# A change to a kernel

A Trainium2 kernel in raw Bass. Each change is traced through the code before it is run; then its result is given, and at the end why.

## The inputs

From the reference program:

~~~python
D_MODEL = 1024
BATCH = 1
SEQ = 2048
DEPTH = 1
DEC_BATCH = 8
DEC_SEQ = 4
PAST_LEN = 2048
PAGE_SIZE = 128
W_GROUP = D_MODEL // 4
D_MIX = 4 * W_GROUP
N_HEADS = 4
HEAD_DIM = W_GROUP // N_HEADS
N_IN_COLS = 9 * W_GROUP
CONV_A = 4
CONV_B = 3
RGLRU_C = 8.0
POOL_WINDOWS = (2, 4, 8, 16)
POOL_BUF = max(POOL_WINDOWS) - 1
POOL_GROUP = W_GROUP // len(POOL_WINDOWS)
D_FF = 4 * D_MODEL
Q_BLOCK = 128
SB_BIAS_INIT = -7.0
ALPHA = (2.0 * DEPTH) ** 0.25
BETA = (8.0 * DEPTH) ** -0.25
LN_EPS = 1e-5
kernel_name = "hybrid_parallel_heads_decode_step"
~~~

The reference program's inputs, by name, type and shape:

~~~text
x_prompt: float32 [1, 2048, 1024]
x_sample: float32 [8, 4, 1024]
cache_k: float32 [1, 160, 128, 4, 64]
cache_v: float32 [1, 160, 128, 4, 64]
state_rglru_h: float32 [1, 8, 256]
state_conv_a: float32 [1, 8, 3, 256]
state_conv_b: float32 [1, 8, 2, 256]
state_pool: float32 [1, 8, 15, 256]
page_table: int32 [8, 16]
ln_in_g: float32 [1024]
ln_in_b: float32 [1024]
w_in: float32 [1, 1024, 2304]
conv_a_w: float32 [1, 4, 256]
conv_a_b: float32 [1, 256]
lru_wa: float32 [1, 4, 64, 64]
lru_ba: float32 [1, 256]
lru_wx: float32 [1, 4, 64, 64]
lru_bx: float32 [1, 256]
lru_lambda: float32 [1, 256]
conv_b_w: float32 [1, 3, 256]
sb_bias: float32 [1, 4]
pool_w: float32 [1, 4, 64, 64]
pool_scale: float32 [1, 256]
w_out: float32 [1, 1024, 1024]
ln1_g: float32 [1, 1024]
ln1_b: float32 [1, 1024]
w_ff1: float32 [1, 1024, 4096]
w_ff2: float32 [1, 4096, 1024]
ln2_g: float32 [1, 1024]
ln2_b: float32 [1, 1024]
~~~

## The kernel

This version passes the check below. Parts that the changes do not touch are left out, as marked.

~~~python
from contextlib import ExitStack, contextmanager
import numpy as np
import concourse.bass as bass
from concourse import mybir
F32 = mybir.dt.float32
F32R = mybir.dt.float32r
I32 = mybir.dt.int32
ACT = mybir.ActivationFunctionType
ALU = mybir.AluOpType
P = 128
D = 1024
KT = D // P
SEQ = 2048
DECB, DECT = 8, 4
SMP = DECB * DECT
# ... lines 16 to 36 left out
NH = 4
# ... lines 38 to 72 left out
def base_of(b):
    return PRE + STEPS_B * b
def step_at(n):
    if n < KT:
        return "out", 0, 0, n
    if n < PRE:
        return "late", 0, 0, n - KT
    b, r = divmod(n - PRE, STEPS_B)
# ... lines 81 to 101 left out
STEPS_B = FT + FT + KT
PRE = KT + 2
N_STEPS = PRE + NB * STEPS_B - KT
CH = SEQ // CHW
SETS = [(c, h, a) for c in range(CH) for h in range(NH) for a in range(c, -1, -1)]
N_SETS, N_UNITS = len(SETS), 4 * len(SETS)
FIRST = [SETS.index((c, h, c)) for c in range(CH) for h in range(NH)]
FINAL = [SETS.index((c, h, 0)) for c in range(CH) for h in range(NH)]
# ... lines 110 to 116 left out
ROWS2 = (1, 2, 4, 6)
# ... lines 118 to 143 left out
K_AT, V_AT = 10, 33
# ... lines 145 to 160 left out
def last_bank(half, m):
    if half == 0:
        return (N_P + N_STEPS - 3 + m) % 3
# ... lines 164 to 168 left out
def build(nc, x_all, w_all, pvec, lnp, rows2, gates_a, gates_x, poolw, sbh, sbr, masks, ident_d, ck, cv, ptab,
          st_h, st_a, st_b, st_p, y_out, kv_out, so_out):
    ctx = ExitStack()
    with ctx:
        def sb(name, shape, dt=F32, stack=ctx):
            return stack.enter_context(nc.sbuf_tensor(name, shape, dt))
# ... lines 175 to 177 left out
        x1_d = nc.dram_tensor("x1_scratch", (KT, P, TOK), F32, kind="Internal").ap()
        vt_d = nc.dram_tensor("v_scratch", (CH, 2, P, 2, 4 * P), F32, kind="Internal").ap()
        y_d = nc.dram_tensor("mixed_scratch", (KT, P, TOK), F32, kind="Internal").ap()
        PS = ctx.enter_context(nc.psum_tensor("PS", [P, 8, 512], F32))
        ident = sb("ident", [P, P])
        raw = sb("w_raw", [P, 2, KT * P])
        wh = sb("w_hi", [P, 2, KT * P], F32R)
        wl = sb("w_lo", [P, 2, KT * P], F32R)
        pv = sb("pv", [P, 2, NPV])
        ln_gb = sb("ln_gb", [P, 4, KT])
        mask = sb("mask", [P, DECT + 32])
        hs = sb("hs", [P, 2, DECB])
        bias_h = sb("bias_h", [P, NH + 1])
        nbias_h = sb("nbias_h", [P, NH + 1])
        bn = sb("bn", [P, 4, 2, 6])
        mv = sb("mv", [P, 4, 2])
        var = sb("var", [P, 4])
        std = sb("std", [P, 4])
        rstd = sb("rstd", [P, 4])
        nmr = sb("nmr", [P, 4])
        gsel = sb("gsel", [P, 2, 3, P])
        lam = sb("lam", [P, 2, 8])
        so = sb("so", [P, 2, SO_N])
        bmask = sb("bmask", [P, DECB, DECT])
        with ExitStack() as e1:
            xlate = sb("x_late", [P, NB - 2, 2, KT, BLK], F32R, e1)
            stage = sb("stage", [P, STG, BLK], F32, e1)
            xearly = sb("x_early", [P, 2, 2, KT, BLK], F32R, e1)
            with ExitStack() as f:
                whp = [sb("w_hi_2", [P, KT * P], F32R, f)]
                wlp = [sb("w_lo_2", [P, KT * P], F32R, f)]
                whp.append(sb("w_hi_3", [P, KT * P], F32R, f))
                wlp.append(sb("w_lo_3", [P, KT * P], F32R, f))
                rows_a = sb("rows_a", [P, NR, D], F32, f)
                xf = sb("x_full", [P, 4, BLK], F32, f)
            with ExitStack() as f:
# ... lines 214 to 240 left out
        def x_full(b, k, n=1):
            t = xf2 if b < NB - 1 and k >= 4 else xf
            return t[:, k % 4:k % 4 + n, :] if n > 1 else t[:, k % 4, :]
        def x_rows(b):
            return rows_b if b % 2 else rows_a
        def wp_hi(p):
            if p >= NC_IN:
                return w_hi(p - NC_IN)
            return wh[:, p_slot(p), :] if p_slot(p) < 2 else whp[p_slot(p) - 2][:, :]
        def wp_lo(p):
            if p >= NC_IN:
                return w_lo(p - NC_IN)
            return wl[:, p_slot(p), :] if p_slot(p) < 2 else wlp[p_slot(p) - 2][:, :]
        with ExitStack() as e:
            ah = sb("a_hi", [P, KT, BLK], F32R, e)
# ... lines 256 to 261 stand in the diff
            ptb = sb("ptb", [1, DECB * NPG], I32, e)
            sb("behind_ptb", [P, 2 * BLK - P], F32, e)
            with ExitStack() as e4:
                khl = sb("k_hi_lo", [P, 2, 2, CHW], F32R, e4)
                vmk = sb("v_made", [P, 2, 4, P], F32R, e4)
                vhl = sb("v_hi_lo", [P, 4, P], F32R, e4)
                qs = sb("q_hi_lo", [P, 2, CHW], F32R, e4)
                nP = sb("n_prompt", [P, 5, CHW + 1], F32, e4)
                sP = sb("s_prompt", [P, 3, CHW], F32, e4)
                wth = sb("wT_hi", [P, 4, CHW], F32R, e4)
                wtl = sb("wT_lo", [P, 4, CHW], F32R, e4)
            with ExitStack() as e4:
                ghl = sb("pages_hi_lo", [P, 2, 2, 4 * 2 * P], F32R, e4)
                sS = sb("s_sample", [P, PAST + SMP], F32, e4)
                kqs = sb("qkv_sample", [P, 6, SMP], F32, e4)
                knw = sb("k_new_hi_lo", [P, 2, 2, SMP], F32R, e4)
# ... lines 278 to 337 left out
        s_qn = sem("q_new_split")
        s_qw, s_kn, s_nm = sem("q_windows_made"), sem("k_new_split"), sem("new_masked")
# ... lines 340 to 368 left out
        def place_free(eng, other, b, k):
# ... lines 370 to 376 left out
            elif b:
# ... lines 378 to 401 left out
            def op(self, ins):
                self.up(ins)
                self.sync()
# ... lines 405 to 414 left out
        def _(sp):
# ... lines 416 to 440 left out
            const(ident[:, :], ident_d)
# ... lines 442 to 452 left out
            const(bias_h[:, 0:NH], sbh)
            const(bias_h[:, NH:NH + 1], sbr)
# ... lines 455 to 487 left out
            def load_q(w):
                c, h = divmod(w, NH)
# ... lines 490 to 522 left out
            def attention(tau):
# ... lines 524 to 531 left out
                if tau % 4 == 2 and (tau + 6) // 4 in FIRST:
                    load_q(FIRST.index((tau + 6) // 4))
                if tau % 4 == 3 and (tau - 7) // 4 in FINAL:
                    w = FINAL.index((tau - 7) // 4)
                    c, h = divmod(w, NH)
# ... lines 537 to 562 left out
            def sample_inputs():
                sp.wait_ge(s_yc_st, 16 * CH * NH)
                sp.wait_ge(s_pt, 16)
                for c in range(2):
                    for n, src in enumerate((proj_d[AT[Q, c]], kv_out[c], kv_out[2 + c])):
                        sp.dma_start(kqs[:, 2 * n + c, :], src[:, SEQ:TOK]).then_inc(s_kqs, 16)
# ... lines 569 to 604 left out
            for n in range(N_STEPS):
                b, r = divmod(n - PRE, STEPS_B)
                if b == 3:
# ... lines 608 to 610 left out
                    for u in range(RING, SUNITS, 2):
                        if r == (K_AT + (u - RING) // 2 if u < 32 + RING else V_AT + (u - 36) // 2):
# ... lines 613 to 617 left out
                if n + 4 < N_STEPS:
# ... lines 619 to 621 left out
                if n < PRE:
                    continue
                if b >= 1 and r - 1 in ROWS2:
                    store_row(b - 1, ROWS2.index(r - 1))
# ... lines 626 to 646 left out
        def _(pe):
            def turn_back(b, k):
# ... lines 649 to 653 left out
                for j in range(NR):
                    ins = pe.transpose(PS[:, 4 + k % 4, j * ROW:(j + 1) * ROW], x_rows(b)[0:ROW, j, k * P:(k + 1) * P],
                                       ident[0:ROW, 0:ROW])
# ... lines 657 to 701 left out
            def scores(t):
                v, i, w, top = unit(t)
                if i == 0:
                    pe.wait_ge(s_klo, v + 1)
                    if v in FIRST:
                        pe.wait_ge(s_qlo, FIRST.index(v) + 1)
# ... lines 708 to 710 left out
                q = qs[:, (c * NH + h) % 2, i * P:(i + 1) * P]
                pe.matmul(PS[:, 6, 0:w], q, khl[:, v % 2, 0, 0:w], start=True, stop=False)
                pe.matmul(PS[:, 6, 0:w], q, khl[:, v % 2, 1, 0:w], start=False, stop=True).then_inc(s_z, 1)
            def turn(t):
# ... lines 715 to 718 left out
                for j in range(w // P):
                    ins = pe.transpose(PS[:, 5 + 2 * (t % 2), j * P:(j + 1) * P], sP[:, t % 3, j * P:(j + 1) * P], ident[:, :])
                ins.then_inc(s_tr, 1)
            def turn_v(m):
# ... lines 723 to 725 left out
                for j in range(4):
                    ins = pe.transpose(PS[:, 4, j * P:(j + 1) * P], vmk[:, 0, j, :].bitcast(F32), ident[:, :])
                ins.then_inc(s_vtr, 1)
            def weigh(v):
# ... lines 730 to 732 left out
                if v in FIRST and v:
                    pe.wait_ge(s_yc, FIRST.index(v))
# ... lines 735 to 741 left out
                    scores(tau)
                if 2 <= tau < N_UNITS + 2:
                    turn(tau - 2)
                if tau in V_AT_SLOT:
                    turn_v(V_AT_SLOT[tau])
                if tau % 4 == 2 and 0 <= (tau - 6) // 4 < N_SETS:
                    weigh((tau - 6) // 4)
            def attention_paused(done):
                pe.wait_ge(s_sn, min(done, N_UNITS))
                pe.wait_ge(s_wtl, min(done - 2, N_UNITS))
                pe.wait_ge(s_vlo, v_tiles_done(done))
            def q_window(b, hp):
                return qw[:, (2 * b + hp) * P:(2 * b + hp + 1) * P]
            def sample_new():
                pe.wait_ge(s_kqs, 96)
# ... lines 757 to 763 stand in the diff
                for hp in range(2):
                    for qpart, kpart in ((0, 0), (1, 0), (0, 1), (1, 1)):
                        ins = pe.matmul(PS[:, 3, 0:SMP], qn[:, qpart, hp, :], knw[:, kpart, hp, :],
                                        start=(hp == 0 and qpart == 0 and kpart == 0), stop=(hp == 1 and qpart == 1 and kpart == 1))
                ins.then_inc(s_zd, 1)
            def sample_turn(u):
                pe.wait_ge(s_pg[u % RING], 64 * (u // RING + 1))
                if u < 2:
                    pe.wait_ge(s_vnl, 1)
                else:
                    pe.wait_ge(s_glo, u - 1)
                for hp in range(2):
                    for g in range(4):
                        ins = pe.transpose(PS[:, 4 + 2 * (u % 2) + hp, g * P:(g + 1) * P],
                                           pg[:, u % RING, g * 2 * P + hp * P:g * 2 * P + (hp + 1) * P], ident[:, :])
                ins.then_inc(s_ktr, 1)
# ... lines 780 to 785 stand in the diff
                    for part in range(2):
                        ins = pe.matmul(PS[:, 3, :], q_window(b, hp), ghl[:, u % 2, part, hp * CHW:(hp + 1) * CHW],
                                        start=(u % 4 == 0 and hp == 0 and part == 0), stop=(u % 4 == 3 and hp == 1 and part == 1))
                ins.then_inc(s_used, 1)
            def sample_w_turn(k):
                pe.wait_ge(s_ws, k + 1)
                if k >= 2:
                    pe.wait_ge(s_wsl, k - 1)
                else:
                    pe.wait_ge(s_glo, 32)
                if k == 0:
                    pe.transpose(PS[0:SMP, 5, 0:P], sS[:, PAST:PAST + SMP], ident[:, :])
                for j in range(4):
                    t = 4 * (3 - k) + j
                    ins = pe.transpose(PS[:, 4 + 2 * (k % 2), j * P:(j + 1) * P], sS[:, t * P:(t + 1) * P], ident[:, :])
                ins.then_inc(s_wsT, 1)
            def sample_values(m):
# ... lines 803 to 809 left out
                    pe.wait_ge(s_yrow, b - 1)
                for g in range(4):
                    for part in range(2):
                        ins = pe.matmul(out, wsp[:, 4 * c + g, b, :], ghl[:, m % 2, part, g * 2 * P:(g + 1) * 2 * P],
                                        start=(c == 0 and g == 0 and part == 0), stop=False)
                ins.then_inc(s_used, 1)
                if c == 3:
                    pe.matmul(out, wnw[:, b, :], vnw[:, 0, :], start=False, stop=False)
                    pe.matmul(out, wnw[:, b, :], vnw[:, 1, :], start=False, stop=True).then_inc(s_vac, 1)
            def sample_pairs(four):
                pe.wait_ge(s_yrow, 4 * four + 4)
                for hp in range(2):
                    ins = pe.matmul(PS[:, 5, hp * 64 + 32 * four:hp * 64 + 32 * four + 32], yrow[:, four, hp * P:(hp + 1) * P],
                                    sel[:, hp, :, :].rearrange("p b s -> p (b s)"), start=True, stop=True)
                ins.then_inc(s_ysel, 1)
# ... lines 825 to 830 stand in the diff
                    sample_turn(u)
                if 0 <= u - 2 < 32:
                    sample_scores(u - 2)
                if 0 <= u < 32 and not first_of_window:
                    sample_turn(u)
                if half == 0 and 0 <= r - (K_AT + 19) < 4:
                    sample_w_turn(r - (K_AT + 19))
                m = 2 * (r - 1 - V_AT) + half
                if 0 <= m < 32:
                    sample_values(m)
                if half == 1 and r - V_AT in (9, 17):
                    sample_pairs((r - V_AT - 9) // 8)
            def free_bank(n):
                kind, b, q, i = step_at(n)
                if kind == "up":
                    pe.wait_ge(s_r, b * FT + q * KT + i + 1)
                elif kind == "down":
                    pe.wait_ge(s_fev, b * FT + q * KT + i + 1)
                elif kind == "late":
# ... lines 850 to 852 left out
            def dense(n, groups=range(KT)):
                kind, b, q, i = step_at(n)
                if 0 in groups:
                    pe.wait_ge(s_wl, n + (NC_IN + 1))
                    if n >= 3:
                        free_bank(n - 3)
                    else:
                        pe.wait_ge(s_ev1, N_P - 2 + n)
                order = KORD if kind == "out" or (kind == "up" and q == 3 and i == KT - 1) else range(KT)
                mh_, ml_ = (hh, hl) if kind == "down" else (ah, al)
                if kind == "late":
                    mh_, ml_ = x_hi(NB - 1), x_lo(NB - 1)
                out = PS[:, (N_P + n) % 3, 0:BLK]
                for g in groups:
                    k = order[g]
                    if b == 3 and n >= base_of(3) and g == 4:
                        sample(n - base_of(3), 1)
                    if n == KT and g == 2:
                        pe.wait_ge(s_oev, KT)
                        second_half(xr, 0)
                    if n == KT + 1 and g == 4:
                        norm1_back(0, range(4))
                    if i == 0:
                        if kind == "down":
                            pe.wait_ge(s_hl, b * FT + q * KT + k + 1)
                        elif kind == "up" and q == 0:
                            pe.wait_ge(s_xl, (NB + b) * KT + k + 1)
                        elif kind == "out" and g % 2 == 0:
                            pe.wait_ge(s_yl, b * 4 + g // 2 + 1)
                    w_h, w_l = w_hi(n)[:, k * P:(k + 1) * P], w_lo(n)[:, k * P:(k + 1) * P]
                    pe.matmul(out, w_h, mh_[:, k, :], start=(g == 0), stop=False)
                    pe.matmul(out, w_h, ml_[:, k, :], start=False, stop=False)
                    ins = pe.matmul(out, w_l, mh_[:, k, :], start=False, stop=(g == KT - 1))
                    if kind == "up" and q == 3 and i == KT - 1 and b < NB - 1 and g in (1, 3, 5):
                        ins.then_inc(s_afree, 1)
                if KT - 1 in groups:
                    ins.then_inc(s_step, 1)
            def last_tiles(half):
                for m in range(3):
                    n = N_STEPS - 3 + m
# ... lines 893 to 908 left out
            def forward(src, e, j, lnb):
                for k in range(KT):
                    bank = 4 + 2 * (j % 2) + k // 4
                    ins = pe.transpose(PS[0:ROW, bank, (k % 4) * P:(k % 4 + 1) * P], src[:, k, j * ROW:(j + 1) * ROW], ident[:, :])
                ins.then_inc(s_ft, 1)
            def first_half(src):
                for j in range(NR):
                    for k in range(4):
                        ins = pe.transpose(PS[0:ROW, 4 + j, k * P:(k + 1) * P], src[:, k, j * ROW:(j + 1) * ROW], ident[:, :])
                    ins.then_inc(s_fh, 1)
            def second_half(src, done, js=range(NR)):
                for j in js:
                    pe.wait_ge(s_fc, done + j + 1)
                    for k in range(4):
                        ins = pe.transpose(PS[0:ROW, 4 + j, k * P:(k + 1) * P], src[:, 4 + k, j * ROW:(j + 1) * ROW], ident[:, :])
# ... lines 924 to 932 left out
            def norm1_back(b, ks):
                for k in ks:
                    if b == 0 and k < 4:
                        pe.wait_ge(s_natd, NR)
                        pe.wait_ge(s_nat, NATB + k + 1)
                    if b and k == 0:
                        pe.wait_ge(s_nat, NATB + b * NR + NR)
                    if k >= 4:
                        pe.wait_ge(s_xfd if k % 2 else s_xfa, XFB + b * 4 + (k - 4) // 2 + 1)
                    for j in range(NR):
                        ins = pe.transpose(PS[:, 4 + k % 4, j * ROW:(j + 1) * ROW], nat3[0:ROW, j, k * P:(k + 1) * P],
                                           ident[0:ROW, 0:ROW])
                    ins.then_inc(s_bt, 1)
# ... lines 946 to 951 left out
            pe.wait_ge(s_const, CONST_ALL)
            for j in range(NB * GRP, N_P):
                if j - 1 in A_AT:
                    a_gates(A_AT[j - 1])
                if j - 2 in D_AT:
                    d_product(D_AT[j - 2])
                if j == FIN_AT + 7:
                    pe.wait_ge(s_agev, 4 * NB)
                    pe.wait_ge(s_dev, 2 * NB)
                for tau in p_taus(j, 0):
                    attention(tau)
                project(j, p_taus(j, 1))
            for n in range(N_STEPS):
                b, r = divmod(n - PRE, STEPS_B)
                if n == KT - 3:
# ... lines 967 to 974 stand in the diff
                if b >= 0:
                    if b < NB - 1 and r in (65, 67):
                        if r == 65 and b < len(SHARE):
                            attention_paused(ALONE + sum(SHARE[:b + 1]))
                        norm1_row(b + 1, r - 65)
                        norm1_row(b + 1, r - 64)
                    if b < NB - 1 and r in (69, 70, 71):
                        norm1_back(b + 1, (2 * r - 138, 2 * r - 137))
                    if b >= 1 and r == 0:
                        norm1_back(b, (6, 7))
                    if b >= 1 and r in ROWS2:
                        norm2_row(b - 1, ROWS2.index(r))
                    if b >= 1 and r == 8:
                        pe.wait_ge(s_row, b * NR)
                    if b == 3:
                        sample(r, 0)
                if n in SLOT_AT:
                    attention(SLOT_AT[n])
                if n == 0:
# ... lines 994 to 1000 stand in the diff
            pe.wait_ge(s_hev, 6)
            second_half(acc, NR, (2, 3))
        @block.scalar
        def _(act):
            own = Tally(act, s_act)
            def split_hi(p):
                act.wait_ge(s_raw[p % 2], 16 * (p // 2 + 1))
                if p >= 4:
                    act.wait_ge(s_pst, last_p_step(freed_by(p)) + 1)
                if p == FIN + 1:
                    act.wait_ge(s_mst[0], 16 * 2 * NB)
                act.activation(wp_hi(p), raw[:, p % 2, :], ACT.Copy).then_inc(s_wh, 1)
            def norm(src, dst, j, col):
                act.activation(dst, src, ACT.Identity, bias=nmr[0:ROW, col:col + 1], scale=rstd[0:ROW, col:col + 1]).then_inc(s_nat, 1)
            def block_std(b):
# ... lines 1016 to 1066 left out
            def a_act(n):
# ... lines 1068 to 1071 left out
                act.activation(ar[:, :], PS[:, 6, 0:BLK], ACT.Sigmoid, bias=pv[:, c, PBA:PBA + 1]).then_inc(s_agev, 1)
                act.wait_ge(s_agp, 2 * n + 2)
                act.activation(ai[:, :], PS[:, 7, 0:BLK], ACT.Sigmoid, bias=pv[:, c, PBX:PBX + 1]).then_inc(s_agev, 1)
# ... lines 1075 to 1080 left out
            def d_act(n):
                act.wait_ge(s_dgp, n + 1)
                if n:
                    act.wait_ge(s_mst[2], 16 * n)
                act.activation(d6[:, :], PS[:, 5, 0:BLK], ACT.Copy, bias=0.0, scale=pv[:, n // NB, PSC:PSC + 1]).then_inc(s_dev, 1)
            def round_q(w):
                act.wait_ge(s_qin, 32 * (w + 1))
                if w >= 2:
                    act.wait_ge(s_z, 4 * FIRST[w - 1])
                act.activation(qs[:, w % 2, :], qst[:, :], ACT.Copy).then_inc(s_qhi, 1)
            def round_k(v):
                act.wait_ge(s_kin2, 32 * (v + 1))
                if v >= 2:
                    act.wait_ge(s_z, 4 * (v - 1))
                act.activation(khl[:, v % 2, 0, :], kst[:, :], ACT.Copy).then_inc(s_khi, 1)
# ... lines 1096 to 1101 stand in the diff
                act.wait_ge(s_z, t + 1)
                if t == 0:
                    act.wait_ge(s_pst, P_AT[NC_IN - 1, 1] + 1)
                if t >= 3:
                    act.wait_ge(s_tr, t - 2)
                act.activation(sP[:, t % 3, 0:w], PS[:, 6, 0:w], ACT.Sigmoid, scale=HD ** -0.5, bias=bias_h[:, h:h + 1])
                if t >= 5:
                    act.wait_ge(s_w, t - 4)
                    act.wait_ge(s_car, t)
                act.activation(nP[:, t % 5, 0:w], PS[:, 6, 0:w], ACT.Sigmoid, scale=-HD ** -0.5, bias=nbias_h[:, h:h + 1]).then_inc(s_sn, 1)
            def round_w(t):
                v, i, w, top = unit(t)
                act.wait_ge(s_tr, t + 1)
                if i == 0 and v:
                    act.wait_ge(s_av, v)
# ... lines 1117 to 1124 left out
            def attention(tau):
# ... lines 1126 to 1129 left out
                if tau % 4 == 1 and (tau + 3) // 4 in FIRST:
                    round_q(FIRST.index((tau + 3) // 4))
# ... lines 1132 to 1135 left out
                if tau % 4 == 2 and (tau - 6) // 4 in FINAL:
                    low_part(FINAL.index((tau - 6) // 4))
            def hi_ahead(n):
                if n >= N_STEPS:
# ... lines 1140 to 1196 left out
            def norm1_back(b, ks):
                for k in ks:
                    if k % 2 == 0:
                        act.wait_ge(s_bt, (NB + b) * KT + k + 1)
                        act.activation(xr[:, k, :], PS[:, 4 + k % 4, 0:BLK], ACT.Identity, bias=ln_gb[:, 3, k:k + 1],
                                       scale=ln_gb[:, 2, k:k + 1]).then_inc(s_xfa, 1)
                        wait_apart(act, s_xfa, XFB + b * 4 + k // 2 + 1)
                    else:
                        act.wait_ge(s_xfd, XFB + b * 4 + k // 2 + 1)
                    act.activation(ah[:, k, :], xr[:, k, :], ACT.Copy).then_inc(s_xh, 1)
# ... lines 1207 to 1213 left out
            def sample_sigmoids(c):
# ... lines 1215 to 1217 left out
                act.activation(sS[:, cols], zS[:, 0:w], ACT.Sigmoid, bias=bias_h[:, NH:NH + 1], scale=HD ** -0.5)
                act.activation(nS[:, cols], zS[:, 0:w], ACT.Sigmoid, bias=nbias_h[:, NH:NH + 1], scale=-HD ** -0.5).then_inc(s_sns, 1)
# ... lines 1220 to 1239 left out
            def sample(r):
                if r == K_AT - 1:
                    act.wait_ge(s_vnt, 1)
                    act.activation(vnw[:, 0, :], PS[0:SMP, 4, 0:2 * P], ACT.Copy).then_inc(s_vnh, 1)
                if r == K_AT:
                    sample_sigmoids(-1)
                for u in range(2 * (r - K_AT), 2 * (r - K_AT) + 2):
                    if 0 <= u < 32:
                        pages_hi(u)
                if r - K_AT >= 2 and (r - K_AT - 2) % 2 == 0 and (r - K_AT - 2) // 2 < 8:
                    z_low(2 + (r - K_AT - 2) // 2)
                if r - K_AT >= 5 and (r - K_AT - 5) % 4 == 0 and (r - K_AT - 5) // 4 < 4:
                    sample_sigmoids((r - K_AT - 5) // 4)
                if 0 <= r - (K_AT + 19) < 4:
                    sample_w_hi(r - (K_AT + 19))
                for m in range(2 * (r - V_AT), 2 * (r - V_AT) + 2):
                    if 0 <= m < 32:
                        pages_hi(32 + m)
                if r - V_AT >= 2 and (r - V_AT - 2) % 2 == 0 and (r - V_AT - 2) // 2 < DECB:
                    sample_rows((r - V_AT - 2) // 2)
            for j in range((NB - 1) * GRP, N_P):
                if j == NB * GRP:
                    act.wait_ge(s_const, CONST_ALL)
                    act.wait_ge(s_lam, 1)
                    own.up(act.activation(lam[:, :, 1], lam[:, :, 0], ACT.Exp, scale=-1.0))
                    act.wait_ge(s_lam, 2)
                    own.up(act.activation(lam[:, :, 3], lam[:, :, 2], ACT.Ln))
                    act.wait_ge(s_lam, 3)
# ... lines 1268 to 1273 stand in the diff
                    for tau in p_taus(j, half):
                        attention(tau)
                put_out(j)
                if j in SPLIT:
                    split_hi(SPLIT[j])
                if j >= N_P - 3:
                    split_y(0, j - (N_P - 3))
                if j in A_AT:
                    a_act(A_AT[j])
                if j - 1 in D_AT:
                    d_act(D_AT[j - 1])
            hi_ahead(2)
            split_y(0, 3)
            for n in range(N_STEPS + 1):
                b, r = divmod(n - PRE, STEPS_B)
# ... lines 1289 to 1294 left out
                if b == 3:
                    sample(r)
                if n:
                    hi_ahead(n + 2)
                if n in SLOT_AT:
                    attention(SLOT_AT[n])
                b, r = divmod(n - PRE, STEPS_B)
                if n == KT - 3:
                    act.wait_ge(s_yl, 4)
                    half_copies(0)
                    act.activation(std[0:ROW, :], ident[0:ROW, 0:NR], ACT.Sqrt).then_inc(s_root, 1)
                    wait_apart(act, s_root, 2)
                if n == KT:
                    half_norms(0, 0)
                if n == KT + 1:
# ... lines 1310 to 1315 stand in the diff
                if b >= 0 and n < N_STEPS:
                    if b < NB - 1 and r == 55:
                        for g in range(3):
                            split_y(b + 1, g)
                    if b < NB - 1 and r in (65, 67):
                        norm1_rows(b + 1, (r - 65, r - 64))
                    if b < NB - 1 and r in (69, 70, 71):
                        norm1_back(b + 1, (2 * r - 138, 2 * r - 137))
                    if b >= 1 and r == 0:
# ... lines 1325 to 1330 stand in the diff
        @block.vector
        def _(dve):
            own = Tally(dve, s_dve)
            def split_lo(p):
                dve.wait_ge(s_wh, p + 1)
                dve.tensor_tensor(wp_lo(p), raw[:, p % 2, :], wp_hi(p).bitcast(F32), ALU.subtract).then_inc(s_wl, 1)
            def block_var(b):
                if b:
                    dve.wait_ge(s_xin[b % 2], 16 * NR * (b // 2 + b % 2))
                for j in range(NR):
                    if b == 0:
                        dve.wait_ge(s_xr0[j], 16)
                    for h in range(2):
                        ins = dve.bn_stats(bn[0:ROW, j, h, :], x_rows(b)[0:ROW, j, h * 512:(h + 1) * 512])
                own.up(ins)
# ... lines 1346 to 1367 left out
            def block_back(b, ks):
                for k in ks:
                    if k % 2:
# ... lines 1371 to 1374 left out
                        for d in (k - 1, k):
                            dve.wait_ge(s_xh, b * KT + d + 1)
                            dve.tensor_tensor(x_lo(b)[:, d, :], x_full(b, d), x_hi(b)[:, d, :].bitcast(F32), ALU.subtract).then_inc(s_xl, 1)
# ... lines 1378 to 1394 left out
            def op(ins):
                own.up(ins)
                own.sync()
# ... lines 1398 to 1496 left out
            def d_mix(n):
# ... lines 1498 to 1523 left out
                for rows, t in ((low, d1), (high, d2)):
                    own.up(dve.scalar_tensor_tensor(out=d5[rows, 0:n0], in0=t[rows, BUFP:BUFP + n0], scalar=pv[rows, c, PINV:PINV + 1],
                                                    in1=x[rows, BUFP:BUFP + n0], op0=ALU.mult, op1=ALU.subtract))
                    if b == NB - 1:
                        own.up(dve.scalar_tensor_tensor(out=d5[rows, n0:BLK].rearrange("p (b t) -> p b t", b=DECB),
                                                        in0=ext_at(t, BUFP)[rows][:, :, BUFP:], scalar=pv[rows, c, PINV:PINV + 1],
                                                        in1=ext_at(x, BUFP)[rows][:, :, BUFP:], op0=ALU.mult, op1=ALU.subtract))
                own.sync()
                if b == 0:
# ... lines 1533 to 1536 left out
                    op(dve.tensor_tensor(d5[:, 0:16], d5[:, 0:16], x[:, BUFP:BUFP + 16], ALU.subtract))
                dve.sem_inc(s_dmean, 1)
            def round_q(w):
                dve.wait_ge(s_qhi, w + 1)
                dve.tensor_tensor(qs[HD:P, w % 2, :], qst[HD:P, :], qs[HD:P, w % 2, :].bitcast(F32), ALU.subtract).then_inc(s_qlo, 1)
            def round_k(v):
                dve.wait_ge(s_khi, v + 1)
                dve.tensor_tensor(khl[:, v % 2, 1, :], kst[:, :], khl[:, v % 2, 0, :].bitcast(F32), ALU.subtract).then_inc(s_klo, 1)
            def round_v(m):
                dve.wait_ge(s_vhi, m + 1)
                dve.tensor_tensor(vmk[:, :, :, HD:P], PS[:, 4, :].rearrange("p (j h d) -> p h j d", h=2, d=HD),
                                  vmk[:, :, :, 0:HD].bitcast(F32), ALU.subtract).then_inc(s_vlo, 1)
            def scan(t):
# ... lines 1550 to 1552 left out
                if top:
                    dve.wait_ge(s_masked, 2 * TOPS.index(t) + 2)
# ... lines 1555 to 1561 left out
            def round_w(t):
# ... lines 1563 to 1565 left out
                dve.tensor_tensor(wtl[:, 0:nj, i * P:(i + 1) * P], PS[:, 5 + 2 * (t % 2), 0:w].rearrange("p (j q) -> p j q", q=P),
                                  wth[:, 0:nj, i * P:(i + 1) * P].bitcast(F32), ALU.subtract).then_inc(s_wtl, 1)
# ... lines 1568 to 1572 left out
            def attention(tau):
# ... lines 1574 to 1577 left out
                if tau % 4 == 1 and (tau + 3) // 4 in FIRST:
                    round_q(FIRST.index((tau + 3) // 4))
# ... lines 1580 to 1583 left out
                if tau % 4 == 3 and (tau - 7) // 4 in FINAL:
                    head(FINAL.index((tau - 7) // 4))
            def lo_ahead(n):
                if n >= N_STEPS:
                    return
                dve.wait_ge(s_wh, n + (NC_IN + 1))
                dve.tensor_tensor(w_lo(n), raw[:, n % 2, :], w_hi(n).bitcast(F32), ALU.subtract).then_inc(s_wl, 1)
            def result(n):
# ... lines 1592 to 1599 left out
                elif q == 0:
# ... lines 1601 to 1606 left out
            def hidden_lo(n):
# ... lines 1608 to 1610 left out
                dve.tensor_tensor(hl[:, i, :], hf[:, f % 2, :], hh[:, i, :].bitcast(F32), ALU.subtract).then_inc(s_hl, 1)
            def split_y(b, g):
                k = KORD[2 * g]
                dve.wait_ge(s_yh, b * 4 + g + 1)
                dve.tensor_tensor(al[:, k:k + 2, :], yin[:, k:k + 2, :], ah[:, k:k + 2, :].bitcast(F32), ALU.subtract).then_inc(s_yl, 1)
# ... lines 1616 to 1658 left out
            def last_rows(js, between):
# ... lines 1660 to 1669 left out
                for j in js:
                    for half in range(2):
                        row = nat3[0:ROW, j, half * 512:half * 512 + 512]
                        src = PS[0:ROW, 4 + j, :] if half else row
                        own.up(dve.scalar_tensor_tensor(out=row, in0=src, scalar=mv[0:ROW, j, 0:1],
                                                        in1=gb2[0:ROW, 0, half * 512:half * 512 + 512], op0=ALU.subtract, op1=ALU.mult))
# ... lines 1676 to 1696 left out
            def norm1_back(b, ks):
                for k in ks:
                    if k % 2:
                        dve.wait_ge(s_bt, (NB + b) * KT + k + 1)
                        dve.tensor_scalar(xr[:, k, :], PS[:, 4 + k % 4, 0:BLK], ln_gb[:, 2, k:k + 1], ln_gb[:, 3, k:k + 1],
                                          ALU.mult, ALU.add).then_inc(s_xfd, 1)
                for k in ks:
                    dve.wait_ge(s_xh, (NB + b) * KT + k + 1)
                    dve.tensor_tensor(al[:, k, :], xr[:, k, :], ah[:, k, :].bitcast(F32), ALU.subtract).then_inc(s_xl, 1)
            def norm2_row(b, j):
# ... lines 1707 to 1713 left out
                op(dve.scalar_tensor_tensor(out=row, in0=PS[0:ROW, bank:bank + 2, :].rearrange("p a b -> p (a b)"),
                                            scalar=mv[0:ROW, j, 0:1], in1=gb2[0:ROW, 0, :], op0=ALU.subtract, op1=ALU.mult))
                dve.scalar_tensor_tensor(out=row, in0=row, scalar=rstd[0:ROW, j:j + 1], in1=gb2[0:ROW, 1, :], op0=ALU.mult,
                                         op1=ALU.add).then_inc(s_row, 1)
            def sample_new(part):
                if part == 0:
                    dve.wait_ge(s_kqs, 96)
                    own.up(dve.memset(qn[:, :, :, :].bitcast(F32), 0.0))
                    op(dve.memset(qw[:, :].bitcast(F32), 0.0))
                def window(half, h, part):
                    rows = slice(HD * (h % 2), HD * (h % 2) + HD)
                    a = (2 * 4 * half + h // 2) * P + h * DECT + HD * (half ^ part)
                    return qw[rows, a:a + 4 * 272].rearrange("p (b s) -> p b s", s=272)[:, :, 0:DECT]
                def q_rows(half, h):
                    rows = slice(HD * (h % 2), HD * (h % 2) + HD)
                    return kqs[rows, h // 2, 16 * half:16 * half + 16].rearrange("p (b t) -> p b t", b=4)
                def q_new(h, part):
                    rows = slice(HD * (h % 2), HD * (h % 2) + HD)
                    return qn[rows, part, h // 2, :].rearrange("p (b s) -> p b s", s=16)[:, :, h * DECT:(h + 1) * DECT]
                def q_all(h):
                    rows = slice(HD * (h % 2), HD * (h % 2) + HD)
                    return kqs[rows, h // 2, :].rearrange("p (b t) -> p b t", b=DECB)
# ... lines 1736 to 1753 stand in the diff
                dve.wait_ge(s_vnh, 1)
                dve.tensor_tensor(vnw[:, 1, :], PS[0:SMP, 4, 0:2 * P], vnw[:, 0, :].bitcast(F32), ALU.subtract).then_inc(s_vnl, 1)
            def z_add(e):
                half = e % 2
                rows = slice(HD * half, HD * half + HD)
                dve.wait_ge(s_zlow, e - 1)
                if half == 0:
                    dve.wait_ge(s_sns, e // 2)
                dve.tensor_tensor(zS[rows, :], zlow[rows, :], PS[rows, 3, :], ALU.add).then_inc(s_zadd, 1)
            def z_new():
                dve.wait_ge(s_zd, 1)
                dve.tensor_copy(zS[:, 0:SMP], PS[:, 3, 0:SMP]).then_inc(s_zadd, 2)
            def pages_lo(u):
                dve.wait_ge(s_ghi, u + 1)
                src = PS[:, 4 + 2 * (u % 2):6 + 2 * (u % 2), :].rearrange("p a b -> p (a b)") if u < 32 else pg[:, u % RING, :]
                dve.tensor_tensor(ghl[:, u % 2, 1, :], src, ghl[:, u % 2, 0, :].bitcast(F32), ALU.subtract).then_inc(s_glo, 1)
# ... lines 1770 to 1780 left out
                piece = nS[:, first:last]
                op(dve.tensor_tensor_scan(rev(piece), rev(piece), rev(piece), nS[:, last:last + 1], ALU.mult, ALU.bypass))
                dve.tensor_tensor(sS[:, first:last], sS[:, first:last], nS[:, first + 1:last + 1], ALU.mult).then_inc(s_ws, 1)
            def sample_w_lo(k):
                dve.wait_ge(s_wsh, k + 1)
                if k == 0:
                    own.up(dve.tensor_tensor(wnw[:, :, 16:32], PS[0:SMP, 5, 0:P].rearrange("p (b r) -> p b r", r=16),
                                             wnw[:, :, 0:16].bitcast(F32), ALU.subtract))
                t = 4 * (3 - k)
                dve.tensor_tensor(wsp[:, t:t + 4, :, 16:32], PS[:, 4 + 2 * (k % 2), :].rearrange("p (j b r) -> p j b r", b=DECB, r=16),
                                  wsp[:, t:t + 4, :, 0:16].bitcast(F32), ALU.subtract).then_inc(s_wsl, 1)
            def sample_result():
                dve.wait_ge(s_ysel, 2)
                for h in range(NH):
                    rows = slice(HD * (h % 2), HD * (h % 2) + HD)
                    src = PS[rows, 5, 64 * (h // 2):64 * (h // 2) + DECB * 8].rearrange("p (b s) -> p b s", s=8)
# ... lines 1797 to 1804 stand in the diff
                for u in range(2 * (r - K_AT), 2 * (r - K_AT) + 2):
                    if 0 <= u < 32:
                        pages_lo(u)
                if r - K_AT >= 2 and (r - K_AT - 2) % 2 == 0 and (r - K_AT - 2) // 2 < 8:
                    z_add(2 + (r - K_AT - 2) // 2)
                if 0 <= r - (K_AT + 18) < 4:
                    sample_scan(r - (K_AT + 18))
                if 0 <= r - (K_AT + 19) < 4:
                    sample_w_lo(r - (K_AT + 19))
                for m in range(2 * (r - V_AT), 2 * (r - V_AT) + 2):
                    if 0 <= m < 32:
                        pages_lo(32 + m)
                if r == V_AT + 18:
                    sample_result()
            for j in range(NB * GRP + 1, N_P):
# ... lines 1820 to 1846 left out
            for n in range(N_STEPS + 1):
                tau = SLOT_AT.get(n, -1)
                b, r = divmod(n - PRE, STEPS_B)
                if 0 <= b < NB - 1 and r == 56:
                    split_y(b + 1, 3)
                if n and n - 1 < N_STEPS - 3 and step_at(n - 1)[0] in ("out", "down"):
# ... lines 1853 to 1863 left out
                b, r = divmod(n - PRE, STEPS_B)
# ... lines 1865 to 1868 left out
                if n == KT + 1:
                    norm1_back(0, (0, 1))
                    norm1_back(0, (2, 3))
                if n == PRE:
                    norm1_back(0, (4, 5))
                    norm1_back(0, (6, 7))
                if n == N_STEPS - 3:
                    half_stats(NR)
                if b >= 0 and n < N_STEPS:
# ... lines 1878 to 1882 left out
                    if b < NB - 1 and r in (69, 70, 71):
                        norm1_back(b + 1, (2 * r - 138, 2 * r - 137))
                    if b >= 1 and r == 0:
                        norm1_back(b, (6, 7))
                    if b >= 1 and r in ROWS2:
                        norm2_row(b - 1, ROWS2.index(r))
# ... lines 1889 to 1996 left out
def kernel(**inputs):
# ... lines 1998 to 2018 left out
    arrays = {
# ... lines 2020 to 2022 left out
        "sbh": np.broadcast_to(f["sb_bias"][0], (P, NH)),
# ... lines 2024 to 2039 left out
    def prompt(a):
        return np.ascontiguousarray(a[:SEQ].reshape(1, 1, SEQ, NH, HD))
    def sample(a):
        return np.ascontiguousarray(a[SEQ:].reshape(1, DECB, DECT, NH, HD))
# ... lines 2044 to 2053 left out
~~~

## The check

Each version is built for the chip and then run in the instruction-level simulator with its race detector on. The run must end, and the outputs must be finite and agree with the reference within bounds. A version can fail by a data race, a semaphore race, a deadlock, NaN or inf, wrong values, a read of memory that it has not written, or a refusal by the build. The simulator fills memory that was never written with NaN and refuses most reads of bytes that still belong to an earlier tile.

## Change 1, to the kernel above

~~~diff
--- before.py
+++ after.py
@@ -256,6 +256,7 @@
             al = sb("a_lo", [P, KT, BLK], F32R, e)
             xr = sb("x_residual", [P, KT, BLK], F32, e)
             acc = sb("mlp_sum", [P, KT, BLK], F32, e)
+            tried = sb("sigmoid_tried", [P, 8], F32, e)
             hh = sb("h_hi", [P, KT, BLK], F32R, e)
             hl = sb("h_lo", [P, KT, BLK], F32R, e)
             hf = sb("h_full", [P, 2, BLK], F32, e)
@@ -757,7 +758,7 @@
                 for hp in range(2):
                     ins = pe.transpose(PS[0:SMP, 4, hp * P:(hp + 1) * P], kqs[:, 4 + hp, :], ident[:, :])
                 ins.then_inc(s_vnt, 1)
-                pe.wait_ge(s_qw, 2 * NH)
+            def sample_new_scores():
                 pe.wait_ge(s_qn, NH)
                 pe.wait_ge(s_kn, 1)
                 pe.wait_ge(s_yc, CH * NH)
@@ -780,6 +781,8 @@
             def sample_scores(u):
                 b, q = u % DECB, u // 4
                 pe.wait_ge(s_glo, u + 1)
+                if u == 0:
+                    pe.wait_ge(s_qw, 2 * NH)
                 if u % 4 == 0:
                     pe.wait_ge(s_zadd, q + 2)
                 for hp in range(2):
@@ -825,6 +828,8 @@
             def sample(r, half):
                 if r == K_AT - 1 and half == 0:
                     sample_new()
+                if r == K_AT - 1 and half == 1:
+                    sample_new_scores()
                 u = 2 * (r - K_AT) + half
                 first_of_window = u % 4 == 2
                 if 0 <= u < 32 and first_of_window:
@@ -967,8 +972,6 @@
                     attention_paused(ALONE)
                     pe.wait_ge(s_oev, 4)
                     first_half(xr)
-                if n == PRE:
-                    norm1_back(0, range(4, KT))
                 if n == N_STEPS - 3:
                     pe.wait_ge(s_fev, NB * FT - 4)
                     first_half(acc)
@@ -994,7 +997,14 @@
                     for groups in (range(6), range(6, KT)):
                         for m in range(3):
                             dense(m, groups)
-                elif 2 < n < N_STEPS - 3:
+                elif n == PRE:
+                    dense(n, range(4))
+                    norm1_back(0, range(4, KT))
+                    dense(n + 1, range(4))
+                    dense(n + 2, range(4))
+                    for m in range(3):
+                        dense(n + m, range(4, KT))
+                elif PRE + 2 < n < N_STEPS - 3 or 2 < n < PRE:
                     dense(n)
             last_tiles(0)
             last_tiles(1)
@@ -1096,6 +1106,8 @@
             def round_v(m):
                 act.wait_ge(s_vtr, m + 1)
                 act.activation(vmk[:, :, :, 0:HD], PS[:, 4, :].rearrange("p (j h d) -> p h j d", h=2, d=HD), ACT.Copy).then_inc(s_vhi, 1)
+            def load_sigmoid(i):
+                act.activation(tried[:, i:i + 1], ident[:, i:i + 1], ACT.Sigmoid)
             def sigmoids(t):
                 v, i, w, top = unit(t)
                 c, h, a = SETS[v]
@@ -1268,6 +1280,7 @@
                 if j == FIN_AT + 7:
                     round_q(0)
                     round_k(0)
+                    load_sigmoid(0)
                 for half in range(2):
                     if half and j in V_AT_STEP:
                         round_v(V_AT_STEP[j])
@@ -1310,6 +1323,7 @@
                     norm1_back(0, range(4))
                 if n == PRE:
                     norm1_back(0, range(4, KT))
+                    load_sigmoid(1)
                 if n == N_STEPS - 3:
                     act.wait_ge(s_out, 16 * NR * (NB - 1))
                     half_copies(NR)
@@ -1325,6 +1339,8 @@
                         norm1_back(b, (6, 7))
                     if b >= 1 and r in ROWS2:
                         norm2_std(b - 1, ROWS2.index(r))
+                        if r == ROWS2[-1]:
+                            load_sigmoid(1 + b)
             for js in ((0, 1), (2, 3)):
                 act.wait_ge(s_ve, NB + NR * (2 * NB - 1) + js[1] + 1)
                 act.activation(std[0:ROW, js[0]:js[1] + 1], var[0:ROW, js[0]:js[1] + 1], ACT.Sqrt).then_inc(s_std, 2)
@@ -1736,18 +1752,19 @@
                 if part == 1:
                     for h in range(NH):
                         own.up(dve.tensor_copy(q_new(h, 0), q_all(h)))
+                    op(dve.tensor_copy(knw[:, 0, :, :], kqs[:, 2:4, :]))
+                if part == 2:
+                    for h in range(NH):
+                        dve.tensor_tensor(q_new(h, 1), q_all(h), q_new(h, 0).bitcast(F32), ALU.subtract).then_inc(s_qn, 1)
+                    dve.tensor_tensor(knw[:, 1, :, :], kqs[:, 2:4, :], knw[:, 0, :, :].bitcast(F32), ALU.subtract).then_inc(s_kn, 1)
                     for half in range(2):
                         for h in range(NH):
                             own.up(dve.tensor_copy(window(half, h, 0), q_rows(half, h)))
                     own.sync()
-                if part == 2:
-                    for h in range(NH):
-                        dve.tensor_tensor(q_new(h, 1), q_all(h), q_new(h, 0).bitcast(F32), ALU.subtract).then_inc(s_qn, 1)
+                if part == 3:
                     for half in range(2):
                         for h in range(NH):
                             dve.tensor_tensor(window(half, h, 1), q_rows(half, h), window(half, h, 0).bitcast(F32), ALU.subtract).then_inc(s_qw, 1)
-                    op(dve.tensor_copy(knw[:, 0, :, :], kqs[:, 2:4, :]))
-                    dve.tensor_tensor(knw[:, 1, :, :], kqs[:, 2:4, :], knw[:, 0, :, :].bitcast(F32), ALU.subtract).then_inc(s_kn, 1)
                     ones = ident[:, :].rearrange("p (b h q s) -> p h q b s", b=4, h=2, q=2)
                     own.up(dve.tensor_tensor(sel[:, :, :, :], ones[:, 0], ones[:, 1], ALU.add))
             def v_new_lo():
@@ -1797,8 +1814,8 @@
                     src = src[:, :, DECT * (h % 2):DECT * (h % 2) + DECT]
                     dve.tensor_copy(ycs[rows, h // 2, :].rearrange("p (b t) -> p b t", b=DECB), src).then_inc(s_yse, 1)
             def sample(r):
-                if r in (K_AT - 5, K_AT - 3, K_AT - 2):
-                    sample_new((K_AT - 5, K_AT - 3, K_AT - 2).index(r))
+                if K_AT - 5 <= r <= K_AT - 2:
+                    sample_new(r - (K_AT - 5))
                 if r == K_AT - 1:
                     v_new_lo()
                     z_new()
~~~

### Trace

1. The hunks in order.
- `tried` [P, 8] F32 joins stack `e` after `acc`, 32 bytes per partition.
- PE: `sample_new` is split. The bank 3 matmuls become `sample_new_scores`, called at r = 9, half 1. The wait `s_qw >= 8` moves to `sample_scores(0)`.
- PE: `norm1_back(0, range(4, KT))` moves behind `dense(PRE, range(4))`. Steps PRE..PRE+2 run as groups 0-3, then groups 4-7.
- ACT: `load_sigmoid(i)` writes `tried[:, i]` from `ident[:, i]`. It is called at j = FIN_AT+7 (i = 0), n = PRE (i = 1) and r = 6 (i = 1+b).
- DVE: `sample_new` gets four parts at r = 5..8. `knw` moves up and the windows move down.

2. Numbers. KT = 8 and PRE = 10. `NB * FT - 4` and four values of q give FT = 32 and STEPS_B = 72, which fits r up to 71. The sample work sits in b = 3 with TOK = 2080, so NB = 4 is read from the code.

3. PE waits at n = 10. Steps 10, 11, 12 are "up", b = 0, q = 0, i = 0, 1, 2. Their banks (N_P+10..12) % 3 are three different banks, so the open accumulation groups do not clear each other's bits. `norm1_back` transposes into banks 4..7. The branch `PRE + 2 < n` skips n = 11 and 12, and `2 < n < PRE` keeps 3..9. Each step increments `s_step` once, in order. For k = 4..7 only i = 0 waits on `s_xl`. `dense(10, range(4, 8))` runs first among the second halves, so steps 11 and 12 read `ah`/`al` behind those waits. For k = 0..3 they come behind `dense(10, range(4))`.

4. Can `dense(12, range(4))` wait on work that needs step 10 to finish? It needs `s_wl >= 12 + NC_IN + 1` and `free_bank(9)`. ACT calls `hi_ahead(n + 2)`, so the high part of weight 12 is issued at ACT iteration 10. ACT handles results at most for step n-1 before it, going by the DVE line `step_at(n - 1)`; ACT's lines 1289-1294 are left out. The weight slot count in `w_hi` is also left out. The passing code at n = 0 already holds weights 0, 1, 2 open together, which requires three live slots. DVE's `lo_ahead` call is in lines 1853-1863, ahead of its `norm1_back(0, (4, 5))` at n == PRE. PE issues its own `norm1_back` before `dense(11)`, so that chain is served. The printed lines show no cycle.

5. Moved blocks at n = 11 and 12 of the loop. For n = 11 and 12 any `SLOT_AT` attention slots would now run after the dense work rather than before it. They use banks 4..7 under their own waits. Whether ACT waits on `s_z` before `hi_ahead(12)` depends on `SLOT_AT`: in iteration 10, `hi_ahead` precedes `attention`, and slots up to n = 10 are issued on PE before `dense(10)`. This order holds.

6. DVE parts. Part 1 ends in `op(...)`, which is `own.up` then `own.sync`, so the `q_new(h, 0)` and `knw[:, 0]` copies complete before part 2 subtracts. Part 2 ends in `own.sync()` before part 3 reads `window(half, h, 0)`. The memsets of part 0 are synced. The counts stay at `s_qn` 4, `s_kn` 1 and `s_qw` 8. On PE `qw` is read only through `q_window` in `sample_scores`, and u = 0 now waits on `s_qw >= 8`. The `own.up` for `sel` is synced by later `op` calls in `sample_scan`, before `s_ws` and long before `sample_pairs`.

7. `sample_new_scores` at r = 9, g = 4. It waits on `s_qn`, `s_kn` and `s_yc`, all produced at or before DVE r = 7. DVE at r = 9 waits on `s_zd` in `z_new`. PE's groups 0-3 of that step need only `s_wl` made two steps ahead and the bank from n-3, so PE reaches g = 4. Bank 3 is reused by `sample_scores(0)` only after `s_zadd >= 2`. No deadlock arises here.

8. `load_sigmoid`: operands. ACT reading SBUF fp32 [128, 1] and writing SBUF is legal. `ident` is loaded by `const`, and ACT waits on `s_const` at j = NB*GRP, ahead of the attention rounds. The columns are 0, 1, then 1+b = 2, 3, 4 for b = 1..3. They are all distinct and below 8, so there is no repeated write. `tried` is never read.

9. `load_sigmoid(0)`: who else owns those bytes? Stack `e` opens after `e1` closes, so it overlays `xlate`, `stage`, `xearly` and the `f` stacks. Take BLK = 520 (2080/4), with bump allocation assumed. One [KT, BLK] tile is 16,640 bytes. `ah`, `al`, `xr` and `acc` cover offsets 0..66,560, and `tried` covers 66,560..66,592. In `e1`, `xlate` is 2·2·8·520·4 = 66,560 bytes, so `stage` begins at exactly 66,560. `tried` therefore overlays the first 8 floats of `stage[:, 0, :]`. In the passing version `hh` lay there.

10. When is the write issued? `load_sigmoid(0)` runs inside the loop `for j in range((NB - 1) * GRP, N_P)`, which calls `put_out(j)` at every j, including after FIN_AT+7. `stage` is [P, STG, BLK], a staging ring for projection results; `put_out` and the store DMAs are left out. The instruction carries no `then_inc` and has no wait of its own. The waits just before it are `s_qin` and `s_kin2`, which concern the q and k loads. Two pairs are exposed:
- A store DMA that still reads `stage` slot 0 while the sigmoid overwrites it. No printed line waits for that DMA here.
- A later write of slot 0. On ACT that is a same-engine write after write, and the new instruction gives no semaphore of its own to wait on.

Corrupted staged values are possible if slot 0 is pending at that moment.

11. `load_sigmoid(1)` at n = PRE writes bytes 4..8 of the same slot. The "late" steps 8 and 9 still project `x_hi(NB - 1)` and may be staged. Their handling is left out, so this is a second exposure that is not settled. The calls at r = 6 come long after staging ends.

12. Shift by 32 bytes. `hh`, `hl`, `hf`, `ptb` and the `e4` tiles all move. The pad `behind_ptb` indicates the overlay on `e1` was tuned to byte boundaries. `hh` is first written after step 10 and starts further into `stage`, which adds no new neighbour at its start. The attention tiles live during projection, and the last one's end moves 32 bytes into whatever follows; those sizes are left out. The SBUF total cannot be formed.

13. Weighing. The reorderings on PE and DVE close on printed waits: `s_qw` at u = 0, the `op` in part 1, and the `s_xl` waits. The new write to `tried[:, 0]` lands on `stage` slot 0 during the projection loop, and no printed line orders it against the store DMA or the next use of that slot. It comes first in time. The forecast is a data race at `load_sigmoid(0)`. A pass stays possible if slot 0 was already drained by waits in the omitted `put_out`. A stale-tile read or wrong values rank below the race.

Verdict before the run: it fails with a data race (chance of passing: 42 in 100).

### Result

The version read memory that it had not written, or went out of bounds.

~~~text
RuntimeError: Attempt to read data for sbuf tensor x_late (id: 26) accessed memory that's potentially conflicting with
  - sigmoid_tried (line 174, 
~~~

## Trying a fix

The message, cut after `line 174, `, says that a read of `x_late` met bytes claimed by `sigmoid_tried`. A `BLK` result fits 512 floats of one bank, so the 520 of step 9 is impossible. With 2080 tokens, `NB` is likely 5 and `BLK` 416. `x_late` then takes 3·2·8·416·4 = 79,872 bytes. `ah`, `al`, `xr` and `acc` take 53,248, so the added `tried` line put its 32 bytes inside `x_late`, likely at the last block's high half, k = 0. `load_sigmoid(0)` writes there at `FIN_AT + 7`, while projection and the later `"late"` steps still read that block. The output needs bytes that nothing else owns throughout. The `ctx` stack gives them; another place in `e` would overlay `e1` again and shift later tiles. No printed tile repeats the slip.

~~~diff
--- before.py
+++ after.py
@@ -200,4 +200,5 @@
         so = sb("so", [P, 2, SO_N])
         bmask = sb("bmask", [P, DECB, DECT])
+        tried = sb("sigmoid_tried", [P, 8])
         with ExitStack() as e1:
             xlate = sb("x_late", [P, NB - 2, 2, KT, BLK], F32R, e1)
@@ -257,5 +258,4 @@
             xr = sb("x_residual", [P, KT, BLK], F32, e)
             acc = sb("mlp_sum", [P, KT, BLK], F32, e)
-            tried = sb("sigmoid_tried", [P, 8], F32, e)
             hh = sb("h_hi", [P, KT, BLK], F32R, e)
             hl = sb("h_lo", [P, KT, BLK], F32R, e)
~~~

`tried` now has its own 32 bytes for the whole kernel, and `e` regains the offsets relative to `e1` that passed before. Six calls use columns 0 to 5, each once. The main risk is space: the peak under `e1` also rises by 32 bytes, and its left-out tiles prevent a total. The reordered steps 10 to 12 and the split sample work could still show a fault that this early stop hid, though their printed waits agree. A pass is more likely. Chance of passing: 77 in 100.

The patched version passed the check.

The run confirms that `tried` outside stack `e` ends the refused read and that 32 more bytes fit; the patched version was not run on a chip. `NB` = 5, `BLK` = 416 and the exact block hit rest on left-out lines. "needs bytes that nothing else owns throughout" is too strong: `hh` overlays `x_late` and passes. This cures the fault, adds no ordering and gives up 32 bytes of overlay. The reorderings were not tested alone.

## Why change 1 failed

The rule comes from the check: most reads of bytes that another tensor has since claimed are refused. The 512-column limit of one matmul output is the Trainium skill's (PSUM — Partial Sum Buffer). Before the change `hh` lay at that offset, and it is first written after step PRE, behind the late steps' reads.

The message does not name the reader. The "late" steps read this block, but a `project(j)` after `FIN_AT + 7`, whose lines are left out, may come first.

By the code a chip would be harmed too: a sigmoid result replaces one live fp32 per partition (not run).

The trace in hindsight. Step 2 went wrong: "so NB = 4 is read from the code". It assumed that b = 3 is the last block. Step 9 built on it with "Take BLK = 520", never tested against `PS`, `[P, 8, 512]`, and its slices `0:BLK`, which exclude 520. With 2080 tokens that test forces NB ≥ 5.

"`stage` begins at exactly 66,560" is therefore false, and the races that steps 10 and 11 raise between `tried` and `stage` do not exist. Step 12's "starts further into `stage`" is false too: `hh` starts over `x_late`. Step 8's list "2, 3, 4 for b = 1..3" is too short, since b runs to NB−1, likely 4, and the columns to 5, still below 8. Step 5's "They use banks 4..7" is not shown for all attention work: the bank of `weigh` is left out, and the wait on `s_yc` before the writes to bank 3 suggests that `weigh` uses bank 3. Step 13 named the right instruction, `load_sigmoid(0)`, but the wrong victim, and ranked the stale read too low.

The patched version passed with the PE and DVE reorderings in place, which agrees with step 13's view of them.

To carry over. When a new tile joins a stack that overlays an earlier stack, find which older tensor holds those bytes and compare the new tile's first write with that tensor's last read. Test any guessed shape against a printed bound, such as the 512 columns of a PSUM bank, before computing offsets from it.
